# A change to a kernel

A Trainium2 kernel in raw Bass. Each change is traced through the code before it is run; then its result is given, and at the end why.

## The inputs

From the reference program:

~~~python
D_MODEL = 1024
BATCH = 1
SEQ = 256
DEPTH = 2
GRID_W = 64
CTX_LEN = 256
N_MIXERS = 2
GLA_HEADS = 4
GLA_DK = D_MODEL // 2
GLA_DV = D_MODEL
GLA_DK_HEAD = GLA_DK // GLA_HEADS
GLA_DV_HEAD = GLA_DV // GLA_HEADS
GLA_LOW_RANK = 16
GLA_GATE_NORM = 16.0
GLA_CHUNK = 64
ROPE_BASE = 10000.0
NA_HEADS = 16
NA_HEAD_DIM = D_MODEL // NA_HEADS
NA_KH = 8
NA_KW = 16
D_FF = 2816
CONV_W = 3
EPS = 1e-6
DEPTH_2 = 1
N_META = 16
D_MIX = D_MODEL
D_HYENA = D_MIX // 2
D_HGRN = D_MIX - D_HYENA
HYENA_ORDER = 2
SHORT_CONV = 3
FILTER_EMB = 33
FILTER_BANDS = (FILTER_EMB - 1) // 2
FILTER_HIDDEN = 64
DECAY_TARGET = 1e-2
FAST_DECAY_PCT = 0.3
SLOW_DECAY_PCT = 1.5
HGRN_HEAD_DIM = 128
HGRN_HEADS = D_HGRN // HGRN_HEAD_DIM
CHUNK = 64
N_GROUPS = 8
EXPERTS_PER_GROUP = 8
N_EXPERTS = N_GROUPS * EXPERTS_PER_GROUP
TOP_K = 2
D_EXPERT = D_MODEL // 2
MOE_BLOCK = 128
D_HYENA_PROJ = (HYENA_ORDER + 1) * D_HYENA
D_HGRN_PROJ = 5 * D_HGRN
D_IN_PROJ = D_HYENA_PROJ + D_HGRN_PROJ
def setup_inputs(seed=0):
    out = dict(first_inputs(seed))
    for name, value in second_inputs(seed + 1).items():
        if name != "x":
            out[name + "_2"] = value
    return out
def setup_inputs(seed=0):
    import zlib
    import numpy as np
    out = dict(_drawn_inputs(seed))
    spreads = {}
    factors = {'norm1_g': 3.395,
     'norm2_g': 3.411,
     'ffn_conv_b': 3.646,
     'gla_a_b': 3.18,
     'gla_norm_g': 5.121,
     'na_rpb': 7.567,
     'conv_b_2': 2.674,
     'filt_freq_2': 6.135,
     'hyena_norm_2': 5.34,
     'lb_fwd_2': 8.0,
     'lb_bwd_2': 8.0,
     'hgrn_norm_2': 6.954,
     'norm_mix_2': 3.166,
     'norm_ffn_2': 4.088,
     'norm_final_2': 5.642}
    for name, (base, spread) in spreads.items():
        noise = np.random.default_rng([zlib.crc32(name.encode()), seed]).standard_normal(out[name].shape)
        drawn = base * np.exp(spread * noise) if base else spread * noise
        out[name] = __import__('jax').numpy.asarray(drawn.astype(out[name].dtype))
    for name, factor in factors.items():
        out[name] = (out[name] * factor).astype(out[name].dtype)
    return out
~~~

## The kernel

This version passes the check below. Parts that the changes do not touch are left out, as marked.

~~~python
from contextlib import ExitStack
import numpy as np
import concourse.bass as bass
from concourse import mybir
F32 = mybir.dt.float32
F32R = mybir.dt.float32r
I32 = mybir.dt.int32
U32 = mybir.dt.uint32
ALU = mybir.AluOpType
ACT = mybir.ActivationFunctionType
AX_X = mybir.AxisListType.X
P = 128
D = 1024
DC = D // P
NT = 256
TT = 512
D_FF = 2816
FC = D_FF // P
HEADS = 4
# ... lines 20 to 22 left out
N_META = 16
T2 = N_META + NT
NFFT = 2 * T2
NF = T2 + 1
HY = 512
HC = HY // P
EMB, HID = 33, 64
NE, NG, EPG = 64, 8, 8
DE = 512
# ... lines 32 to 34 left out
WIN = 32
GE = P // 32
NGRP = NE // GE
EXTRA = (2 * NT - 1) // WIN
MIDDLE = NGRP // 2
KEY = 512
NSLOT = 8
# ... lines 42 to 47 stand in the diff
TTILE = [(0, 128), (128, 128), (256, T2 - 256)]
LATE_T = T2 - 32
# ... lines 50 to 61 left out
KA_N = 4 * 128
KG = {"perm": (0, 128), "cos": (128, 256), "sin": (384, 256), "scan": (640, 512)}
# ... lines 64 to 69 stand in the diff
ADA_AT = [ADA_EARLY + sum(ADA_BATCH[:b]) for b in range(len(ADA_BATCH) + 1)]
def first_block_slabs():
    out = []
    def add(kind, layer, index, kc, w, free, slot, after=None):
# ... lines 74 to 93 left out
    def cycled(kind, frees, order=None):
        wide(kind, [slot() for _ in frees], frees, order)
    ffn(0)
    cycled("na_w_qkv", [("na_q_mm", 4), ("na_q_mm", 8), ("na_k_mm", 4), ("na_k_mm", 8), ("na_v_mm", 8), ("na_v_mm", 16)])
    cycled("na_w_out", [("proj_mm", 12), ("proj_mm", 16)])
# ... lines 99 to 105 stand in the diff
    with ctx:
        def sb(name, shape, dt=F32):
# ... lines 108 to 116 left out
        S = Sems()
        pb = [ctx.enter_context(nc.psum_tensor(f"bank{i}", [P, 512], F32)) for i in range(8)]
# ... lines 119 to 122 left out
        sq = sb("sq", [P, 2, TT])
# ... lines 124 to 127 left out
        one1 = sb("one1", [P, P])
        eps = sb("eps", [P, 1])
# ... lines 130 to 136 left out
        def carve(start=0, tensor=None, limit=None):
            at = [start]
            flat = arena if tensor is None else tensor
            def take(*shape):
                n = int(np.prod(shape))
                v = flat[:, at[0]:at[0] + n]
                at[0] += n
                assert at[0] <= (limit or AW), (at[0], AW)
                if len(shape) == 2:
                    v = v.rearrange("p (a b) -> p a b", b=shape[1])
                if len(shape) == 3:
                    v = v.rearrange("p (a b c) -> p a b c", b=shape[1], c=shape[2])
                return v
            take.at = at
            return take
# ... lines 152 to 154 left out
        ident = ka[:, 0:128]
        in_chunk = [ka[:, 128:256], ka[:, 256:384]]
        striu = ka[:, 384:512]
# ... lines 158 to 193 left out
        def half(w, k):
# ... lines 195 to 220 left out
        zT = xflat[:, 0:DC * NT].rearrange("p (a b) -> p a b", b=NT)
# ... lines 222 to 225 left out
        y_cat, hy_u = t(DC, T2), t(12, T2)
# ... lines 227 to 234 left out
        t0 = carve(0)
# ... lines 236 to 248 left out
        u_tok, yf = t(3, HY), t(6, HY)
        t = carve()
        r_lg, r_t1, r_t2 = t(2, NG + NE), t(2, NE), t(2, NE)
        r_sm, r_oh, r_M = t(20, 2), t(6, 16), t(3, 2, NE)
        r_cnt, r_key, r_gate, r_kg, r_kx = t(7, NE), t(2, 2), t(2, 2), t(2, 2), t(2, 2)
        r_off, r_tab, r_cur, r_T = t(EXTRA), t(EXTRA + 1), t(1), t(4, P)
        assert t.at[0] <= DC * T2
        t = carve(DC * T2)
        z_tok, r_h2 = t(2, D), t(2, D)
        e_xw, y_at = t(2, DC, P), t.at[0]
        y_g = t(2, D)
# ... lines 260 to 269 stand in the diff
        place, place_r, landed, free, owner, count = [], [], [], [], {}, {}
        slot_of = [x[6] for x in slabs]
        for n, (_, _, _, kc, w, f, s, after) in enumerate(slabs):
# ... lines 273 to 294 left out
        e_slot = [arena[:, slot_at[0]:slot_at[0] + 4096], arena[:, slot_at[1]:slot_at[1] + 4096], ring[spec_ring[0]][:, :], hflat,
                  ring[spec_ring[1]][:, :], xflat, ring[out2_ring[0]][:, :], ring[out2_ring[1]][:, :]]
        ones_flat = ones[:, :, :].rearrange("p a b -> p (a b)")
        NINTH = NSLOT
# ... lines 299 to 306 stand in the diff
        block = ctx.enter_context(nc.Block())
# ... lines 308 to 326 left out
        seen = [0, 0]
# ... lines 328 to 341 left out
        def _(sp):
            sp.dma_start(xT[:, :, :], d["xT"].rearrange("p (c t) -> p c t", t=TT)).then_inc(S["xT_in"], 16)
            for n in range(len(slabs)):
                if free[n]:
                    sp.wait_ge(S[free[n][0]], free[n][1])
                if n == out2_slab:
                    sp.wait_ge(S["spec_mm"], 10)
                kc, w = slabs[n][3:5]
                sp.dma_start(place[n], d["slabs"][n, :, 0:kc * w].rearrange("p (c n) -> p c n", n=w)).then_inc(S[landed[n][0]], 16)
            weights = (d["w_gate_2"], d["w_up_2"], d["w_down_2"])
# ... lines 352 to 361 stand in the diff
                if n < NSLOT:
# ... lines 363 to 369 stand in the diff
            sp.wait_ge(S["tables"], 1)
            table = r_tab.bitcast(I32)
            n_extra = sp.value_load(table[0:1, EXTRA:EXTRA + 1], min_val=0, max_val=EXTRA)
            with sp.Fori(0, EXTRA) as j:
                with sp.If(j < n_extra):
                    e = sp.value_load(table[0:1, bass.ds(j, 1)], min_val=0, max_val=NE - 1)
                    sp.wait_ge(S["gu_mm"], GE * MIDDLE)
                    sp.wait_ge(S["down_mm"], GE * MIDDLE)
                    sp.wait_ge(S["x_done"], j + 1)
                    for part in range(3):
                        v = weights[part][bass.ds(e, 1), :, :].rearrange("o p n -> p (o n)")
                        sp.dma_start(e_slot[part], v).then_inc(S["x_in"], 16)
            sp.wait_ge(S["x_done"], n_extra + 1)
            for n in range(3 * GE * MIDDLE, 3 * NE):
                load(n)
            sp.wait_ge(S["out_set"], 1)
            sp.dma_start(out[0:P, :], r_h2[:, 0, :]).then_inc(S["stored"], 16)
            sp.wait_ge(S["stored"], 32)
        @block.gpsimd
        def _(pool):
            for i, n in ((0, 1024), (3, 512)):
                pool.memset(ones[:, i, :], 1.0 / n).then_inc(S["ones_set"], 1)
            pool.memset(one1[:, :], 1.0).then_inc(S["ones_set"], 1)
            pool.memset(ada_sc, 0.0).then_inc(S["zeroed"], 1)
            pool.memset(eps[:, :], EPS).then_inc(S["ones_set"], 1)
# ... lines 395 to 405 left out
                        pool.tensor_tensor(total, sq[:, q0 % 2, 0:T], sq[:, (q0 + 1) % 2, 0:T], ALU.add).then_inc(S["sq_used"], 2)
                    else:
                        pool.wait_ge(S["sq_used"], q0 + c)
                        pool.tensor_tensor(total, total, sq[:, (q0 + c) % 2, 0:T], ALU.add).then_inc(S["sq_used"], 1)
# ... lines 410 to 442 left out
            pool.wait_ge(S["sq_used"], norms["hyena"][0])
# ... lines 444 to 452 left out
            pool.wait_ge(S["o_mm"], A_O + HEADS)
# ... lines 454 to 459 stand in the diff
            def got(n):
                pe.wait_ge(S[landed[n][0]], landed[n][1])
                return place[n]
            def norm_chunk(name, c, chunks, bank, T, n):
# ... lines 464 to 467 left out
                mm(pb[bank][:, 0:T], ON[n], sq[:, (q0 + c) % 2, 0:T], start=c == 0, stop=c == chunks - 1).then_inc(S["sq_used"], 1)
# ... lines 469 to 471 left out
            def residual_norm(name, m, T):
                if m == DC - 1:
                    T = TT if name == "fin" else T
                    pe.wait_ge(S["sq_used"], norms[name][0] + DC - 1)
# ... lines 476 to 529 left out
            def ada_products(g, bank, o):
                w = got(ada_slab(g))
                for c in range(DC):
                    for j in range(4):
                        last = mm(bank[32 * j:32 * j + 32, o:o + P], ada_sc[:, c, :], w[:, c, P * j:P * j + P], start=c == 0, stop=c == DC - 1,
                                  skip_group_check=True)
# ... lines 536 to 687 left out
            for m in range(GLA_AHEAD):
                w = got(FIRST["gla_out"] + m // 4)
                for k in range(6):
                    mm(pb[m][:, :], w[:, k, 128 * (m % 4):128 * (m % 4) + 128], g_qk[:, 4 * (k % 2) + k // 2, :], start=k == 0, stop=False,
                       skip_group_check=True)
# ... lines 693 to 697 left out
            for m in range(DC):
# ... lines 699 to 701 left out
                for k in range(6 if m < GLA_AHEAD else 0, DC):
                    last = mm(pb[m % GLA_AHEAD][:, :], w[:, k, 128 * (m % 4):128 * (m % 4) + 128], g_qk[:, 4 * (k % 2) + k // 2, :], start=k == 0, stop=k == DC - 1,
                              skip_group_check=True)
# ... lines 705 to 747 left out
            def na_out(j):
# ... lines 749 to 758 left out
                for a in range(2):
                    last = mm(pb[j % 2][64 * a:64 * a + 64, 128:256], n_rs[:, (2 * j + a) % 6, 1:2].to_broadcast([P, 64]), ident, start=True, stop=True,
                              skip_group_check=True)
# ... lines 762 to 840 left out
            def head_scores(h):
# ... lines 842 to 846 left out
                for dr in range(2):
                    for tt in range(2):
                        o, t0 = P * (2 * dr + tt), P * tt
# ... lines 850 to 860 left out
                for dr in range(2):
                    for tt in range(2):
                        o, t0 = P * (2 * dr + tt), N_META + P * tt
# ... lines 864 to 874 left out
            def head_out(h):
# ... lines 876 to 881 left out
                for tt in range(2):
# ... lines 883 to 886 left out
                    for i, (c, dr, st) in enumerate(terms):
                        r0 = CH * (c % 2)
                        last = mm(bank[r0:r0 + CH, o:o + P], qe3[:, dr, CH * c:CH * c + CH], q_S[:, st, :], start=False, stop=i == len(terms) - 1,
                                  skip_group_check=True)
# ... lines 891 to 905 left out
            def spectrum(g):
# ... lines 907 to 912 left out
                for a, kt in enumerate(order):
                    r = 32 * (g % 4) if i < 4 else 0
                    rows = slice(r, r + 32) if kt == 2 else slice(0, P)
                    if i < 4:
                        last = mm(bank[:, :], dft_w(i, kt, r0=r), (f_hs if i < 2 else f_hd)[rows, od, kt, :], start=a == 0, stop=a == 2,
                                  skip_group_check=True)
# ... lines 919 to 966 left out
            for od in range(2):
                turn_b, dft_b, inv_b = HY_BANKS[od]
                for c in range(HC):
# ... lines 970 to 975 left out
                    for r in range(4):
                        last = mm(pb[turn_b[2]][32 * r:32 * r + 32, 128 * c:128 * c + 128], hy_u[:, c, LATE_T:T2], ident, start=True, stop=True,
                                  skip_group_check=True)
# ... lines 979 to 981 left out
                def late_tokens():
                    if not od:
                        pe.wait_ge(S["kd_cp"], A_KD + HEADS + 2)
                    for r, (i, ri) in enumerate(FOUR):
                        mm(pb[dft_b[i][ri]][:, :], dft_w(2 * ri + i, 2, r0=32 * r), u_tok[32 * r:32 * r + 32, 2, :], start=True, stop=False,
                           skip_group_check=True)
                def transform(i):
                    if i == 2:
                        pe.wait_ge(S["yf"], 3 * od + 1)
# ... lines 991 to 998 left out
                def back(i):
                    pe.wait_ge(S["yf"], 3 * od + i + 1)
                    m, tiles = (TAIL_M, (4,)) if i == 2 else (P, (i, 2 + i))
                    for c in range(HC):
                        if c == HC - 1 and i == 0 and not od:
                            pe.wait_ge(S["kd_cp"], A_KD + 2 * HEADS)
                        for n in tiles:
                            last = mm(pb[inv_b[c]][:, 0:T2], yf[0:m, n, 128 * c:128 * c + 128], w_inv[0:m, n, :], start=n == 0, stop=n == 4)
                        if i == 2:
                            last.then_inc(S["idft_mm"], 1)
# ... lines 1009 to 1014 left out
                back(1)
# ... lines 1016 to 1063 stand in the diff
                    for i in range(2):
                        last = mm(pb[6 + hf][:, P * c:P * c + n], r_h2[:, i, 512 * hf + P * c:512 * hf + P * c + P], r_S[:, buf, i, 0:n],
                                  start=i == 0, stop=i == 1, skip_group_check=True)
                return last
            def sgt_turn(buf, n):
# ... lines 1069 to 1079 stand in the diff
                    last = pe.transpose(pb[2][:, 64 * a:64 * a + 64], e_hid[0:64, b, P * a:P * a + P], ident[0:64, 0:64])
                return last
# ... lines 1082 to 1085 left out
            def down(b, w):
                for a in range(2):
                    for half_ in range(2):
                        for q in range(4):
                            last = mm(pb[3 + b][32 * q:32 * q + 32, 0:256], e_hT[:, b, 64 * a + 32 * half_:64 * a + 32 * half_ + 32],
                                      w(2 * half_ + a, q), start=a + half_ == 0, stop=a + half_ == 2, skip_group_check=True)
                return last
            def combine_mm(buf, k, n):
# ... lines 1094 to 1106 stand in the diff
                    pe.wait_ge(S["z_add"], 4 * (g - 1))
                gather_mm(g % 2, hf, P).then_inc(S["xw_mm"], 1)
            def slots_turned(g):
                pe.wait_ge(S["S_set"], 2 * g + 2)
# ... lines 1111 to 1123 left out
            def expert(e):
                g, j, b = e // GE, e % GE, e % 2
                if j == 0 or e == 1:
                    pe.wait_ge(S["xw_cp0"], g + 1 + min(e, 1))
# ... lines 1128 to 1134 stand in the diff
                    gather(0, 1)
                    slots_turned(0)
# ... lines 1137 to 1188 left out
        def _(act):
# ... lines 1190 to 1195 left out
            def A(out, in_, func, **kw):
                if func in TABLE_OF:
                    tables(TABLE_OF[func])
                return act.activation(out, in_, func, **kw)
# ... lines 1200 to 1223 left out
                    A(o, b, func, **({} if scale is None else {"scale": scale(u)})).then_inc(S[evsem], 1)
# ... lines 1225 to 1302 left out
            def ffn(l, T):
                for i in range(FC):
# ... lines 1305 to 1314 left out
                    A(f_t1[:, i % 4, 0:T], pb[2 * i % 6][:, 0:T], ACT.Identity, bias=col("fcb", FC * l + i),
                      scale=col("fcw", (3 * l + 1) * FC + i)).then_inc(S["ffn_mid"], 1)
# ... lines 1317 to 1575 left out
            for h in range(HEADS):
                act.wait_ge(S["kd_tr"], A_KD + HEADS + 2 * (h // 2) + 2)
                o = 256 * (h % 2)
                A(y_cat[:, HC + h, N_META:T2], pb[6 + h // 2][:, o:o + 256], ACT.Copy, scale=col("hgn", h)).then_inc(S["kd_cp"], 1)
            for od in range(2):
                for i in range(3):
# ... lines 1582 to 1586 left out
                    A(u_tok[:, i, :], pb[HY_BANKS[od][0][i]][:, :], ACT.Copy).then_inc(S["u_cp"], 1)
# ... lines 1588 to 1611 stand in the diff
            def hidden_turned(b):
                return A(e_hT[:, b, :], pb[2][:, 0:P], ACT.Copy)
# ... lines 1614 to 1620 stand in the diff
                    act.wait_ge(S["comb_mm"], 4 * (g - 1))
                A(r_SgT[:, g % 2, :], pb[5][:, 0:256], ACT.Copy).then_inc(S["sgt_cp"], 1)
            def expert(e):
# ... lines 1624 to 1641 left out
                    act.wait_ge(S["comb_mm"], 4 * (g - 1))
# ... lines 1643 to 1650 stand in the diff
            n_extra = act.value_load(r_tab.bitcast(I32)[0:1, EXTRA:EXTRA + 1], min_val=0, max_val=EXTRA)
# ... lines 1652 to 1657 left out
            for e in range(GE * MIDDLE, NE):
                expert(e)
            tables(LOG_EXP)
# ... lines 1661 to 1669 stand in the diff
            act.wait_ge(S["stored"], 32)
        @block.vector
        def _(dve):
            steps = [0]
            w_count = [0]
            def step(ins):
                steps[0] += 1
                ins.then_inc(S["dve_step"], 1)
                dve.wait_ge(S["dve_step"], steps[0])
            TTn, STT, TS = dve.tensor_tensor, dve.scalar_tensor_tensor, dve.tensor_scalar
# ... lines 1680 to 1682 left out
            def norm_mod(name, k, T):
# ... lines 1684 to 1687 left out
                dve.sem_inc(S["norm_done"], 1)
# ... lines 1689 to 2121 left out
            for od in range(2):
                for i in range(3):
                    m = TAIL_F if i == 2 else P
                    dve.wait_ge(S["dft_mm"], 3 * od + i + 1)
                    if od + i:
                        dve.wait_ge(S["yf"], 3 * od + i)
# ... lines 2128 to 2130 left out
                    if od == 1 and i == 0:
                        dve.wait_ge(S["idft_mm"], HC)
# ... lines 2133 to 2145 left out
                    TTn(yi, t0_, t1_, ALU.add).then_inc(S["yf"], 1)
                for c in range(HC):
                    dve.wait_ge(S["idft_mm"], HC * od + c + 1)
# ... lines 2149 to 2151 left out
                    step(STT(out=v, in0=v, scalar=col("skip", HC * od + c), in1=pb[HY_BANKS[od][2][c]][:, 0:T2], op0=ALU.mult, op1=ALU.add))
# ... lines 2153 to 2175 stand in the diff
            gl = r_lg[:, :, 0:NG]
            def b8(x):
                return x.unsqueeze(2).to_broadcast([P, 2, 8])
# ... lines 2179 to 2192 left out
            def by_expert(k, o):
                return TTn(r_M[:, k, :, :].rearrange("p t (g e) -> p t g e", e=8), oh[0].unsqueeze(3).to_broadcast([P, 2, 8, 8]),
                           o.unsqueeze(2).to_broadcast([P, 2, 8, 8]), ALU.mult)
            by_expert(2, oh[3]).then_inc(S["route_M"], 1)
            by_expert(0, oh[1])
# ... lines 2198 to 2212 stand in the diff
                step(dve.reciprocal(sm[6], sm[5]))
                step(TTn(oh[5], oh[5], b8(sm[6]), ALU.mult))
# ... lines 2215 to 2217 left out
                step(TTn(sm[11], sm[7], sm[9], ALU.add))
                step(dve.reciprocal(sm[12], sm[11]))
# ... lines 2220 to 2231 stand in the diff
                    TS(r_Sg[:, buf, i, 0:n], iota[:, 0:n], kk[:, 0, i:i + 1], r_gate[:, 0, i:i + 1], ALU.is_equal, ALU.mult)
                    last = TS(r_T[:, 2 + i, 0:n], iota[:, 0:n], kk[:, 1, i:i + 1], r_gate[:, 1, i:i + 1], ALU.is_equal, ALU.mult)
                step(last)
                return TTn(r_Sg[:, buf, :, 0:n], r_Sg[:, buf, :, 0:n], r_T[:, 2:4, 0:n], ALU.add)
            def chosen(g):
                dve.wait_ge(S["S_set"], 2 * g)
                step(TS(r_kg, r_key, -float(KEY * GE * g), None, ALU.add))
                if g >= 2:
                    dve.wait_ge(S["xw_mm"], 2 * g)
                    dve.wait_ge(S["sgt_mm"], g - 1)
                choose(g % 2, P, r_kg).then_inc(S["S_set"], 1)
                weigh(g % 2, P, r_kg).then_inc(S["S_set"], 1)
# ... lines 2244 to 2250 stand in the diff
                i, hf = k // 2, k % 2
                z = z_tok[:, i, 512 * hf:512 * hf + 512]
# ... lines 2253 to 2279 left out
            def expert(e):
# ... lines 2281 to 2295 left out
                if j == 0 and g >= 2:
# ... lines 2297 to 2308 stand in the diff
                if e == 1:
# ... lines 2310 to 2312 left out
                if e - 2 == EXTRA:
                    dve.sem_inc(S["tables"], 1)
            added(MIDDLE - 1)
            n_extra = dve.value_load(r_tab.bitcast(I32)[0:1, EXTRA:EXTRA + 1], min_val=0, max_val=EXTRA)
            with dve.Fori(0, EXTRA) as j:
                with dve.If(j < n_extra):
# ... lines 2319 to 2322 left out
                    TS(r_kx, r_key, r_cur, None, ALU.subtract).then_inc(S["x_dve"], 1)
                    dve.wait_ge(S["x_dve"], 7 * j + X_KEY)
                    for i in range(2):
                        TS(r_S[:, 1, i, 0:WIN], iota[:, 0:WIN], r_kx[:, 0, i:i + 1], None, ALU.is_equal).then_inc(S["x_one"], 1)
                        TS(r_T[:, i, 0:WIN], iota[:, 0:WIN], r_kx[:, 1, i:i + 1], None, ALU.is_equal).then_inc(S["x_one"], 1)
                        TS(r_Sg[:, 1, i, 0:WIN], iota[:, 0:WIN], r_kx[:, 0, i:i + 1], r_gate[:, 0, i:i + 1], ALU.is_equal, ALU.mult).then_inc(S["x_one"], 1)
                        TS(r_T[:, 2 + i, 0:WIN], iota[:, 0:WIN], r_kx[:, 1, i:i + 1], r_gate[:, 1, i:i + 1], ALU.is_equal, ALU.mult).then_inc(S["x_one"], 1)
                    dve.wait_ge(S["x_one"], 8 * j + 8)
                    TTn(r_S[:, 1, :, 0:WIN], r_S[:, 1, :, 0:WIN], r_T[:, 0:2, 0:WIN], ALU.add)
# ... lines 2332 to 2338 stand in the diff
                    dve.wait_ge(S["x_pe"], 8 * j + X_DOWN)
                    for q in range(4):
                        last = dve.tensor_copy(y_g[0:WIN, 1, 256 * q:256 * q + 256], pb[4][32 * q:32 * q + WIN, 0:256])
# ... lines 2342 to 2350 left out
            for e in range(GE * MIDDLE, NE):
# ... lines 2352 to 2360 stand in the diff
        return np.pad(a, ((0, 0), (0, P - n)))
    parts = {"c2": np.stack([np.reshape(i["c"], (DC, P)), np.reshape(i["c_ctx"], (DC, P))], 1), "n1": i["norm1_g"], "n2": i["norm2_g"],
# ... lines 2363 to 2366 left out
    return np.ascontiguousarray(np.concatenate([c(parts[n], HID if n in ("fb1", "fb2", "ffr") else P) for n, _ in COLS]).T)
# ... lines 2368 to 2376 left out
def constants():
# ... lines 2378 to 2388 left out
    half = P // 2
# ... lines 2390 to 2436 left out
def kernel(**inputs):
# ... lines 2438 to 2443 left out
    w1 = np.asarray(i["gla_a_w1"][0], np.float32)
# ... lines 2445 to 2451 stand in the diff
        a[n] = i[n][0]
# ... lines 2453 to 2461 left out
~~~

## The check

Each version is built for the chip and then run in the instruction-level simulator with its race detector on. The run must end, and the outputs must be finite and agree with the reference within bounds. A version can fail by a data race, a semaphore race, a deadlock, NaN or inf, wrong values, a read of memory that it has not written, or a refusal by the build. The simulator fills memory that was never written with NaN and refuses most reads of bytes that still belong to an earlier tile.

## Change 1, to the kernel above

~~~diff
--- before.py
+++ after.py
@@ -42,6 +42,9 @@
 X_OFF, X_KEY, X_SET, X_XW, X_HID, X_Y, X_Z = range(1, 8)
 X_GATHER, X_GU, X_TURN, X_DOWN = range(1, 5)
 EPS = 1e-6
+Z_LOGITS, Z_TURNED, Z_RANKS, Z_COUNTS, GU_HALF = 2 * DC - 1, 2 * DC + 1, 2 * DC + 2, 2 * DC + 3, 2 * DC + 4
+def Z_ROWS(c):
+    return 2 * c
 LOG_EXP = "natural_log_exp_and_others"
 GATE_NORM = 16.0
 FT = [(0, 128), (128, 128), (256, NF - 256)]
@@ -64,6 +67,7 @@
 KG_N = 1152
 KR = {"desc": (0, 8), "eio": (8, NE), "iota": (8 + NE, P)}
 KR_N = 8 + NE + P
+KN_N = 256 + DC + D
 ADA_N = 6 * D // 512
 ADA_EARLY = 4
 ADA_BATCH = [2, 3, 3, 3, 3, 2, 2, 2]
@@ -99,7 +103,7 @@
     ffn(1)
     cycled("w_in_2", [("hy_mm", 4), ("hy_mm", 8), ("hy_mm", 12), ("hg_mm", 4), ("hg_mm", 8), ("hg_mm", 12), ("hg_v_mm", 6), ("hg_v_mm", 10)],
            [0, 1, 2, 4, 5, 3, 6, 7])
-    cycled("w_out_2", [("proj_mm", 19), ("proj_mm", 20)])
+    cycled("w_out_2", [("proj_mm", 20), ("proj_mm", 24)])
     return out
 def build(nc, d, out):
     ctx = ExitStack()
@@ -260,10 +264,14 @@
         r_S, r_Sg, r_SgT = t(2, 2, P), t(2, 2, P), t(2, 2 * P)
         e_sg, e_hid, e_hT = t(2, 256), t(2, 256), t(2, P)
         n_acc, n_rstd = t(2, 4), t(2, 2)
-        r_h2T = carve(y_at)(DC, NT)
+        z_ch = carve(y_at)(DC, NT)
+        first_xw = [e_xw[:, 0, :, 0:32].rearrange("p (q a) n -> p a q n", a=2)[:, a, :, :] for a in range(2)]
+        first_rows = e_xw[:, 1, 0:2, :].rearrange("p c n -> p (c n)")
+        sq_out = [x.rearrange("p a b -> p (a b)") for x in (e_sg, e_hid)]
         slot_at = [t.at[0], t.at[0] + 4096]
         t = carve(t.at[0] + 2 * 4096)
-        kr, wr, gains, late_free = t(KR_N), t(DC, NG + NE), t(2, D), t(512)
+        kr, wr, gains, late_free = t(KR_N), t(DC, NG + NE), t(KN_N), t(512)
+        gain_rows, gain_cols, gain_out = gains[:, 0:256], gains[:, 256:256 + DC], gains[:, 256 + DC:KN_N]
         def slot(n):
             return ring[n][:, :]
         slabs = first_block_slabs()
@@ -299,8 +307,8 @@
         ninth = [sq[:, 0, :], sq[:, 1, :], rstd[:, :], ones_flat, cols[:, 0:512], late_free, y_g[:, 1, 0:512], y_g[:, 1, 512:1024]]
         def slot_and_use(n):
             return (n, 1) if n < NSLOT else ((n - 1) % NSLOT, (n - 1) // NSLOT + 1)
-        first_free = [("gate_y", 6 * HEADS), ("gate_y", 6 * HEADS), ("yf", 6), ("idft_mm", 2 * HC), ("idft_mm", 2 * HC), ("z_mm", 4),
-                      ("proj_mm", 19), ("proj_mm", 20)]
+        first_free = [("gate_y", 6 * HEADS), ("gate_y", 6 * HEADS), ("yf", 6), ("idft_mm", 2 * HC), ("idft_mm", 2 * HC), ("route_pool", 2),
+                      ("proj_mm", 20), ("proj_mm", 24)]
         e_ring = {2: spec_ring[0], 4: spec_ring[1], 6: out2_ring[0], 7: out2_ring[1]}
         e_in = [(f"slab_in{e_ring[i]}", count[e_ring[i]]) if i in e_ring else (f"expert_in{i}", 0) for i in range(NSLOT)]
         sems = S
@@ -352,10 +360,9 @@
             def load(n):
                 if n == NINTH:
                     sp.wait_ge(S["hyena_y"], HC)
-                    sp.wait_ge(S["n_act"], 4)
                     for i, home in enumerate(ninth):
                         if i == 6:
-                            sp.wait_ge(S["h2_tr"], 5)
+                            sp.wait_ge(S["z_pe"], Z_ROWS(DC))
                         sp.dma_start(home, weights[n % 3][n // 3, :, 512 * i:512 * i + 512]).then_inc(S["xT_in"], 16)
                     return
                 s, use = slot_and_use(n)
@@ -363,7 +370,13 @@
                     sp.wait_ge(S[first_free[n][0]], first_free[n][1])
                 else:
                     o = n - NSLOT - (1 if n <= 2 * NSLOT else 0)
+                    if o == 0:
+                        sp.wait_ge(S["z_pe"], GU_HALF)
+                        sp.dma_start(e_slot[s][:, 0:2048], weights[n % 3][n // 3, :, 0:2048]).then_inc(S[e_in[s][0]], 16)
                     sp.wait_ge(S["gu_mm" if o % 3 < 2 else "down_mm"], o // 3 + 1)
+                    if o == 0:
+                        sp.dma_start(e_slot[s][:, 2048:4096], weights[n % 3][n // 3, :, 2048:4096]).then_inc(S[e_in[s][0]], 16)
+                        return
                 sp.dma_start(e_slot[s], weights[n % 3][n // 3, :, :]).then_inc(S[e_in[s][0]], 16)
             for n in range(3 * GE * MIDDLE):
                 load(n)
@@ -454,6 +467,10 @@
             pool.dma_start(kr, d["k_route"]).then_inc(S["route_in"], 16)
             pool.dma_start(wr, d["w_route"].rearrange("(c p) n -> p c n", p=P)).then_inc(S["route_in"], 16)
             pool.dma_start(gains, d["k_gains"]).then_inc(S["route_in"], 16)
+            pool.wait_ge(S["route_in"], 48)
+            pool.tensor_tensor(wr, wr, gain_cols.unsqueeze(2).to_broadcast([P, DC, NG + NE]), ALU.mult).then_inc(S["route_pool"], 1)
+            pool.wait_ge(S["idft_mm"], 2 * HC)
+            pool.tensor_copy(z_ch, zT).then_inc(S["route_pool"], 1)
         @block.tensor
         def _(pe):
             mm = pe.matmul
@@ -1016,48 +1033,51 @@
                 back(2)
             w2 = [got(FIRST["out2"] + hf) for hf in range(2)]
             TH = [(i, hf) for i in range(2) for hf in range(2)]
-            def residual_and_scan(b):
-                i, hf = TH[b]
-                t0 = N_META + P * i
-                for c in range(4):
-                    last = mm(pb[b][:, P * c:P * c + P], zT[:, 4 * hf + c, P * i:P * i + P], ident, start=c == 0, stop=False, skip_group_check=True)
-                last.then_inc(S["z_mm"], 1)
-                for k in range(4, DC):
-                    mm(pb[b][:, :], y_cat[:, k, t0:t0 + P], w2[hf][:, k, :], start=False, stop=False, skip_group_check=True)
-            residual_and_scan(0)
+            z_rows = [[pb[4], pb[7]], [pb[5], pb[1]]]
+            def channels(ct, ks):
+                o = NT * (ct % 2)
+                for k in ks:
+                    if ks[0] == 0 and ct == 0:
+                        pe.wait_ge(S["hyena_y"], k + 1)
+                    last = mm(pb[ct // 2][:, o:o + NT], w2[ct // 4][:, k, P * (ct % 4):P * (ct % 4) + P], y_cat[:, k, N_META:T2],
+                              start=k == 4 and ct % 2 == 0, stop=k == 3, skip_group_check=True)
+                return last
+            def logits_and_rows(c):
+                pe.wait_ge(S["z_set"], c + 1)
+                mm(pb[6][0:NG + NE, 0:NT], wr[:, c, :], z_ch[:, c, :], start=c == 0, stop=c == DC - 1, skip_group_check=True).then_inc(S["z_pe"], 1)
+                for i in range(2):
+                    last = pe.transpose(z_rows[i][c // 4][:, P * (c % 4):P * (c % 4) + P], z_ch[:, c, P * i:P * i + P], ident)
+                last.then_inc(S["z_pe"], 1)
+            for ct in range(2):
+                channels(ct, range(4, DC))
             norm_sum("hyena", HC, 3, T2, 512)
-            for b in range(1, 4):
-                if b == 3:
+            for ct in range(2, DC):
+                if ct == 6:
                     pe.wait_ge(S["rstd_ready"], norms["hyena"][1] + 1)
-                residual_and_scan(b)
-            pe.wait_ge(S["hyena_y"], HC)
-            for b, (i, hf) in enumerate(TH):
-                t0 = N_META + P * i
-                for k in range(4):
-                    last = mm(pb[b][:, :], y_cat[:, k, t0:t0 + P], w2[hf][:, k, :], start=False, stop=k == 3, skip_group_check=True)
-                last.then_inc(S["proj_mm"], 1)
-            for b, (i, hf) in enumerate(TH):
-                pe.wait_ge(S["h2_set"], b + 6)
-                for c in range(4):
-                    last = pe.transpose(pb[4 + b][:, P * c:P * c + P], r_h2[:, i, 512 * hf + P * c:512 * hf + P * c + P], ident)
-                last.then_inc(S["h2_tr"], 1)
-            pe.wait_ge(S["route_in"], 48)
+                channels(ct, range(4, DC))
+            for ct in range(DC):
+                channels(ct, range(4)).then_inc(S["proj_mm"], 1)
+                if ct == 1:
+                    pe.wait_ge(S["route_pool"], 1)
+                if ct >= 3 and ct % 2:
+                    logits_and_rows(ct - 3)
+                    logits_and_rows(ct - 2)
+            for c in range(DC - 2, DC):
+                logits_and_rows(c)
+            pe.wait_ge(S["n_act"], 4)
             for i in range(2):
-                pe.wait_ge(S["h2T_act"], i + 1)
-                pe.wait_ge(S["h2T_dve"], i + 1)
-                for c in range(DC):
-                    last = mm(pb[0][:, 72 * i:72 * i + 72], r_h2T[:, c, P * i:P * i + P], wr[:, c, :], start=c == 0, stop=c == DC - 1)
-            last.then_inc(S["h2_tr"], 1)
+                last = pe.transpose(pb[6][:, 256 + 72 * i:256 + 72 * i + 72], r_T[0:NG + NE, i, :], ident[0:NG + NE, 0:NG + NE])
+            last.then_inc(S["z_pe"], 1)
             pe.wait_ge(S["route_M"], 1)
-            mm(pb[1][:, 0:128].rearrange("p (t e) -> p t e", e=NE), striu, r_M[:, 2, :, :], start=True, stop=False, skip_group_check=True)
-            mm(pb[1][:, 64:128], one1[:, :], r_M[:, 2, 0, :], start=False, stop=True, skip_group_check=True).then_inc(S["h2_tr"], 1)
+            mm(pb[0][:, 0:128].rearrange("p (t e) -> p t e", e=NE), striu, r_M[:, 2, :, :], start=True, stop=False, skip_group_check=True)
+            mm(pb[0][:, 64:128], one1[:, :], r_M[:, 2, 0, :], start=False, stop=True, skip_group_check=True).then_inc(S["z_pe"], 1)
             for j in range(2):
-                last = mm(pb[2][:, 0:64], one1[:, :], r_M[:, 2, j, :], start=j == 0, stop=j == 1)
-            last.then_inc(S["h2_tr"], 1)
+                last = mm(pb[2][:, 0:64], one1[:, :], r_M[:, 2, j, :], start=j == 0, stop=j == 1, skip_group_check=True)
+            last.then_inc(S["z_pe"], 1)
             def arrived(n):
                 s, use = slot_and_use(n)
                 name, before = e_in[s]
-                pe.wait_ge(S[name], before + 16 * use)
+                pe.wait_ge(S[name], before + 16 * (use + (s == 0 and use > 1)))
                 return e_slot[s]
             def gather_mm(buf, hf, n):
                 for c in range(4):
@@ -1069,11 +1089,13 @@
                 for i in range(2):
                     last = pe.transpose(pb[5][0:n, P * i:P * i + P], r_Sg[:, buf, i, 0:n], ident)
                 return last
-            def gate_up(b, x, w):
+            def gate_up(b, x, w, half=False):
                 for c in range(DC):
                     for q in range(4):
                         last = mm(pb[b][32 * q:32 * q + 32, 0:256], x[:, c, :], w[q // 2][:, c, 256 * (q % 2):256 * (q % 2) + 256],
                                   start=c == 0, stop=c == DC - 1, skip_group_check=True)
+                    if half and c == DC // 2 - 1:
+                        last.then_inc(S["z_pe"], 1)
                 return last
             def hid_turn(b):
                 for a in range(2):
@@ -1094,13 +1116,18 @@
                 i, hf = TH[k]
                 return mm(pb[(5, 6, 7, 5)[k]][:, :], r_SgT[0:n, buf, P * i:P * i + P], y_g[0:n, buf, 512 * hf:512 * hf + 512], start=True, stop=True)
             def gather_first():
-                pe.wait_ge(S["S_set"], 1)
-                for hf in range(2):
-                    for c in range(4):
-                        for i in range(2):
-                            last = mm(pb[3 + hf][:, P * c:P * c + 32], r_h2[:, i, 512 * hf + P * c:512 * hf + P * c + P], r_S[:, 0, i, 0:32],
-                                      start=i == 0, stop=i == 1, skip_group_check=True)
-                    last.then_inc(S["xw_mm"], 1)
+                pe.wait_ge(S["z_set"], DC + 1)
+                pe.wait_ge(S["h2_set"], 4)
+                for i in range(2):
+                    for q in range(4):
+                        last = mm(pb[3][32 * q:32 * q + 32, 0:256], r_S[:, 0, i, 0:32], r_h2[:, i, 256 * q:256 * q + 256], start=i == 0, stop=i == 1,
+                                  skip_group_check=True)
+                last.then_inc(S["xw_mm"], 1)
+                pe.wait_ge(S["z_set"], DC + 2)
+                for a in range(2):
+                    last = pe.transpose(pb[6 - 3 * a][:, 256:256 + P], first_rows[:, P * a:P * a + P], ident)
+                last.then_inc(S["xw_mm"], 1)
+                pe.wait_ge(S["n_act"], 13)
             def gather(g, hf):
                 pe.wait_ge(S["S_set"], 2 * g + 1)
                 if g >= 2:
@@ -1128,7 +1155,7 @@
                     pe.wait_ge(S["xw_cp1"], g + 1 + min(e, 1))
                 if e >= 2:
                     pe.wait_ge(S["hid"], e - 1)
-                gate_up(b, e_xw[:, g % 2, :, 32 * j:32 * j + 32], [arrived(3 * e + part).rearrange("p (c n) -> p c n", n=DE) for part in range(2)])\
+                gate_up(b, e_xw[:, g % 2, :, 32 * j:32 * j + 32], [arrived(3 * e + part).rearrange("p (c n) -> p c n", n=DE) for part in range(2)], e == 0)\
                     .then_inc(S["gu_mm"], 1)
                 if e == 0:
                     gather(0, 0)
@@ -1588,24 +1615,35 @@
             squares("hyena", HC, lambda c: hy_u[:, c, :], ("hy_z", HC, 1))
             root_factor("hyena", HC, 3, T2)
             tables(LOG_EXP)
-            for b in range(4):
-                i, hf = b // 2, b % 2
-                act.wait_ge(S["h2_set"], b + 1)
-                if b == 0:
-                    act.wait_ge(S["sq_used"], seen[0])
-                if b >= 2:
-                    act.wait_ge(S["n_act"], b - 1)
-                A(sq[:, hf, :], z_tok[:, i, 512 * hf:512 * hf + 512], ACT.Square, accum_out=n_acc[:, 0, b:b + 1]).then_inc(S["n_act"], 1)
-            act.wait_ge(S["h2_set"], 5)
-            A(n_rstd[:, 0, :], n_rstd[:, 0, :], ACT.Ln, bias=eps[:, 0:1], scale=1.0 / D).then_inc(S["n_act"], 1)
-            act.wait_ge(S["n_act"], 5)
+            z_rows = [[pb[4], pb[7]], [pb[5], pb[1]]]
+            def row_squares(hf):
+                for i in range(2):
+                    A(sq_out[i], z_rows[i][hf][:, :], ACT.Square, accum_out=n_acc[:, 0, 2 * hf + i:2 * hf + i + 1]).then_inc(S["n_act"], 1)
+            act.wait_ge(S["z_pe"], Z_ROWS(4))
+            row_squares(0)
+            act.wait_ge(S["n_act"], 2)
+            A(n_acc[:, 1, 0:2], n_acc[:, 0, 0:2], ACT.Identity, bias=eps[:, 0:1], scale=1.0 / D).then_inc(S["n_act"], 1)
+            act.wait_ge(S["z_pe"], Z_LOGITS)
+            A(r_T[0:NG + NE, 0:2, :], pb[6][0:NG + NE, 0:NT].rearrange("p (a n) -> p a n", n=P), ACT.Copy).then_inc(S["n_act"], 1)
+            act.wait_ge(S["z_pe"], Z_ROWS(DC))
+            row_squares(1)
+            act.wait_ge(S["n_act"], 6)
+            for i in range(2):
+                A(n_rstd[:, 0, i:i + 1], n_acc[:, 0, 2 + i:3 + i], ACT.Ln, bias=n_acc[:, 1, i:i + 1], scale=1.0 / D).then_inc(S["n_act"], 1)
+            act.wait_ge(S["n_act"], 8)
             A(n_rstd[:, 0, :], n_rstd[:, 0, :], ACT.Exp, scale=-0.5).then_inc(S["n_act"], 1)
+            act.wait_ge(S["n_act"], 9)
             for i in range(2):
-                act.wait_ge(S["h2_tr"], 2 * i + 1)
-                A(r_h2T[:, 0:4, P * i:P * i + P], pb[4 + 2 * i][:, :].rearrange("p (c n) -> p c n", n=P), ACT.Copy).then_inc(S["h2T_act"], 1)
+                for hf in range(2):
+                    A(r_h2[:, i, 512 * hf:512 * hf + 512], z_rows[i][hf][:, :], ACT.Copy, scale=n_rstd[:, 0, i:i + 1]).then_inc(S["h2_set"], 1)
             for i in range(2):
-                act.wait_ge(S["r_diff"], i + 1)
-                A(r_oh[:, 4 + i, :], r_oh[:, 4 + i, :], ACT.Exp).then_inc(S["r_exp"], 1)
+                for hf in range(2):
+                    A(z_tok[:, i, 512 * hf:512 * hf + 512], z_rows[i][hf][:, :], ACT.Copy).then_inc(S["n_act"], 1)
+            act.wait_ge(S["r_diff"], 2)
+            for k in range(2):
+                for i in range(2):
+                    v = r_oh[:, 4 + k, 8 * i:8 * i + 8]
+                    A(v, v, ACT.Exp, scale=n_rstd[:, 0, i:i + 1]).then_inc(S["r_exp"], 1)
             tables(ACT.Silu)
             def silu(b):
                 return A(e_sg[0:64, b, :], pb[b][0:64, 0:256], ACT.Silu)
@@ -1614,7 +1652,9 @@
             def gathered(g):
                 act.wait_ge(S["xw_mm"], 2 * g + 3)
                 n0 = 0 if g else 32
-                A(e_xw[:, g % 2, 0:4, n0:P], pb[6][:, :].rearrange("p (c n) -> p c n", n=P)[:, :, n0:P], ACT.Copy).then_inc(S["xw_cp0"], 1)
+                for c in range(4):
+                    last = A(e_xw[:, g % 2, c, n0:P], pb[6][:, P * c + n0:P * c + P], ACT.Copy, scale=gain_cols[:, c:c + 1])
+                last.then_inc(S["xw_cp0"], 1)
             def slots_turned(g):
                 act.wait_ge(S["sgt_mm"], g + 1)
                 if g >= 2:
@@ -1643,8 +1683,8 @@
                 for q in range(2):
                     A(y_g[32 * j:32 * j + 32, g % 2, 256 * q:256 * q + 256], pb[3 + b][32 * q:32 * q + 32, 0:256], ACT.Copy).then_inc(S["y_act"], 1)
             act.sem_inc(S["x_done"], 1)
-            act.wait_ge(S["xw_mm"], 1)
-            A(e_xw[:, 0, 0:4, 0:32], pb[3][:, :].rearrange("p (c n) -> p c n", n=P)[:, :, 0:32], ACT.Copy).then_inc(S["xw_cp0"], 1)
+            act.wait_ge(S["xw_mm"], 2)
+            A(first_xw[0], pb[6][:, 256:256 + P].rearrange("p (q n) -> p q n", n=32), ACT.Copy).then_inc(S["xw_cp0"], 1)
             for e in range(GE * MIDDLE):
                 expert(e)
             act.wait_ge(S["tables"], 1)
@@ -1661,9 +1701,9 @@
             for i in range(2):
                 act.wait_ge(S["z_add"], 4 * NGRP - 2 + 2 * i)
                 A(r_h2[:, i, :], z_tok[:, i, :], ACT.Square, accum_out=n_acc[:, 1, i:i + 1]).then_inc(S["n_act"], 1)
-                act.wait_ge(S["n_act"], 7 + 3 * i)
+                act.wait_ge(S["n_act"], 14 + 3 * i)
                 A(n_rstd[:, 1, i:i + 1], n_acc[:, 1, i:i + 1], ACT.Ln, bias=eps[:, 0:1], scale=1.0 / D).then_inc(S["n_act"], 1)
-                act.wait_ge(S["n_act"], 8 + 3 * i)
+                act.wait_ge(S["n_act"], 15 + 3 * i)
                 A(n_rstd[:, 1, i:i + 1], n_rstd[:, 1, i:i + 1], ACT.Exp, scale=-0.5).then_inc(S["n_act"], 1)
             act.wait_ge(S["out_set"], 2)
             act.dma_start(out[P:2 * P, :], r_h2[:, 1, :]).then_inc(S["stored"], 16)
@@ -2153,23 +2193,14 @@
                     TTn(v, v, hy_u[:, 4 * (od + 1) + c, :], ALU.mult).then_inc(S["hy_z"], 1)
             dve.wait_ge(S["hy_z"], 2 * HC)
             norm_plain("hyena", T2, HC, lambda c: y_cat[:, c, :], lambda c: hy_u[:, c, :], lambda c: col("hyn", c), "hyena_y")
-            for b in range(4):
-                i, hf = b // 2, b % 2
-                dve.wait_ge(S["proj_mm"], 2 * DC + b + 1)
-                dve.tensor_copy(z_tok[:, i, 512 * hf:512 * hf + 512], pb[b][:, :]).then_inc(S["h2_set"], 1)
-            dve.wait_ge(S["n_act"], 4)
-            TTn(n_rstd[:, 0, :], n_acc[:, 0, 0:4:2], n_acc[:, 0, 1:4:2], ALU.add).then_inc(S["h2_set"], 1)
+            dve.wait_ge(S["route_pool"], 2)
+            for ct in range(DC):
+                dve.wait_ge(S["proj_mm"], 2 * DC + ct + 2 - ct % 2)
+                v = z_ch[:, ct, :]
+                TTn(v, v, pb[ct // 2][:, NT * (ct % 2):NT * (ct % 2) + NT], ALU.add).then_inc(S["z_set"], 1)
             dve.wait_ge(S["route_in"], 48)
-            dve.wait_ge(S["n_act"], 6)
-            for b in range(4):
-                i, o = b // 2, 512 * (b % 2)
-                STT(out=r_h2[:, i, o:o + 512], in0=z_tok[:, i, o:o + 512], scalar=n_rstd[:, 0, i:i + 1], in1=gains[:, 0, o:o + 512],
-                    op0=ALU.mult, op1=ALU.mult).then_inc(S["h2_set"], 1)
-            for i in range(2):
-                dve.wait_ge(S["h2_tr"], 2 * i + 2)
-                dve.tensor_copy(r_h2T[:, 4:8, P * i:P * i + P], pb[5 + 2 * i][:, :].rearrange("p (c n) -> p c n", n=P)).then_inc(S["h2T_dve"], 1)
-            dve.wait_ge(S["h2_tr"], 5)
-            step(dve.tensor_copy(r_lg, pb[0][:, 0:144].rearrange("p (t e) -> p t e", e=NG + NE)))
+            dve.wait_ge(S["z_pe"], Z_TURNED)
+            step(dve.tensor_copy(r_lg, pb[6][:, 256:400].rearrange("p (t e) -> p t e", e=NG + NE)))
             desc = kr[:, 0:8].unsqueeze(1).to_broadcast([P, 2, 8])
             sm = [r_sm[:, i, :] for i in range(20)]
             oh = [r_oh[:, i, :].rearrange("p (t e) -> p t e", e=8) for i in range(6)]
@@ -2198,15 +2229,15 @@
             step(by_expert(1, oh[2]))
             TTn(oh[4], gl, b8(sm[0]), ALU.subtract).then_inc(S["r_diff"], 1)
             TTn(oh[5], oh[5], b8(sm[4]), ALU.subtract).then_inc(S["r_diff"], 1)
-            dve.wait_ge(S["h2_tr"], 6)
+            dve.wait_ge(S["z_pe"], Z_RANKS)
             eio, iota = kr[:, 8:8 + NE], kr[:, 8 + NE:8 + NE + P]
-            step(TTn(r_t2, pb[1][:, 0:128].rearrange("p (t e) -> p t e", e=NE), eio.unsqueeze(1).to_broadcast([P, 2, NE]), ALU.add))
+            step(TTn(r_t2, pb[0][:, 0:128].rearrange("p (t e) -> p t e", e=NE), eio.unsqueeze(1).to_broadcast([P, 2, NE]), ALU.add))
             ranks = r_T[:, 0:2, :].rearrange("p k (t e) -> p k t e", e=NE)
             step(TTn(ranks, r_t2.unsqueeze(1).to_broadcast([P, 2, 2, NE]), r_M[:, 0:2, :, :], ALU.mult))
             step(dve.tensor_reduce(r_key, ranks, AX_X, ALU.add))
             cnt = r_cnt[:, 0, :]
             def gates():
-                dve.wait_ge(S["r_exp"], 2)
+                dve.wait_ge(S["r_exp"], 4)
                 step(dve.tensor_reduce(sm[2], oh[4], AX_X, ALU.add))
                 step(dve.reciprocal(sm[3], sm[2]))
                 step(dve.tensor_reduce(sm[5], oh[5], AX_X, ALU.add))
@@ -2220,12 +2251,12 @@
                 step(TTn(sm[12], sm[12], sm[3], ALU.mult))
                 step(TTn(r_gate[:, 0, :], sm[12], sm[7], ALU.mult))
                 step(TTn(r_gate[:, 1, :], sm[12], sm[9], ALU.mult))
-            def choose(buf, n, kk):
+            def choose(buf, n, kk, n0=0):
                 for i in range(2):
-                    last = TS(r_T[:, i, 0:n], iota[:, 0:n], kk[:, 1, i:i + 1], None, ALU.is_equal)
+                    last = TS(r_T[:, i, n0:n], iota[:, n0:n], kk[:, 1, i:i + 1], None, ALU.is_equal)
                 step(last)
                 for i in range(2):
-                    last = STT(out=r_S[:, buf, i, 0:n], in0=iota[:, 0:n], scalar=kk[:, 0, i:i + 1], in1=r_T[:, i, 0:n], op0=ALU.is_equal, op1=ALU.add)
+                    last = STT(out=r_S[:, buf, i, n0:n], in0=iota[:, n0:n], scalar=kk[:, 0, i:i + 1], in1=r_T[:, i, n0:n], op0=ALU.is_equal, op1=ALU.add)
                 return last
             def weigh(buf, n, kk):
                 for i in range(2):
@@ -2244,7 +2275,8 @@
             def gathered(g):
                 dve.wait_ge(S["xw_mm"], 2 * g + 4)
                 n0 = 0 if g else 32
-                dve.tensor_copy(e_xw[:, g % 2, 4:8, n0:P], pb[7][:, :].rearrange("p (c n) -> p c n", n=P)[:, :, n0:P]).then_inc(S["xw_cp1"], 1)
+                TTn(e_xw[:, g % 2, 4:8, n0:P], pb[7][:, :].rearrange("p (c n) -> p c n", n=P)[:, :, n0:P],
+                    gain_cols[:, 4:8].unsqueeze(2).to_broadcast([P, 4, P - n0]), ALU.mult).then_inc(S["xw_cp1"], 1)
             def hidden(b):
                 return TTn(e_hid[0:64, b, :], e_sg[0:64, b, :], pb[b][64:128, 0:256], ALU.mult)
             def combined(k):
@@ -2297,12 +2329,16 @@
                     dve.wait_ge(S["comb_mm"], 4 * (g - 1))
                 for q in range(2, 4):
                     dve.tensor_copy(y_g[32 * j:32 * j + 32, g % 2, 256 * q:256 * q + 256], pb[3 + b][32 * q:32 * q + 32, 0:256]).then_inc(S["y_dve"], 1)
-            choose(0, P, r_key).then_inc(S["S_set"], 1)
+            choose(0, 32, r_key).then_inc(S["z_set"], 1)
+            step(choose(0, P, r_key, 32))
+            dve.sem_inc(S["S_set"], 1)
+            dve.wait_ge(S["xw_mm"], 1)
+            TTn(first_rows, pb[3][:, 0:256], gain_rows, ALU.mult).then_inc(S["z_set"], 1)
             dve.wait_ge(S["xw_mm"], 2)
-            dve.tensor_copy(e_xw[:, 0, 4:8, 0:32], pb[4][:, :].rearrange("p (c n) -> p c n", n=P)[:, :, 0:32]).then_inc(S["xw_cp1"], 1)
+            dve.tensor_copy(first_xw[1], pb[3][:, 256:256 + P].rearrange("p (q n) -> p q n", n=32)).then_inc(S["xw_cp1"], 1)
             gates()
             weigh(0, P, r_key).then_inc(S["S_set"], 1)
-            dve.wait_ge(S["h2_tr"], 7)
+            dve.wait_ge(S["z_pe"], Z_COUNTS)
             step(dve.tensor_copy(cnt, pb[2][:, 0:NE]))
             for e in range(GE * MIDDLE):
                 expert(e)
@@ -2332,7 +2368,8 @@
                     TTn(r_Sg[:, 1, :, 0:WIN], r_Sg[:, 1, :, 0:WIN], r_T[:, 2:4, 0:WIN], ALU.add).then_inc(S["x_dve"], 1)
                     dve.wait_ge(S["x_pe"], 8 * j + X_GATHER)
                     for hf in range(2):
-                        dve.tensor_copy(e_xw[:, 1, 4 * hf:4 * hf + 4, 0:WIN], pb[6 + hf][:, :].rearrange("p (c n) -> p c n", n=P)[:, :, 0:WIN])
+                        TTn(e_xw[:, 1, 4 * hf:4 * hf + 4, 0:WIN], pb[6 + hf][:, :].rearrange("p (c n) -> p c n", n=P)[:, :, 0:WIN],
+                            gain_cols[:, 4 * hf:4 * hf + 4].unsqueeze(2).to_broadcast([P, 4, WIN]), ALU.mult)
                     dve.tensor_copy(r_SgT[0:WIN, 1, :], pb[5][0:WIN, 0:256]).then_inc(S["x_dve"], 1)
                     dve.wait_ge(S["x_act"], 2 * j + 1)
                     hidden(1).then_inc(S["x_dve"], 1)
@@ -2352,9 +2389,9 @@
                 expert(e)
             added(NGRP - 1)
             for i in range(2):
-                dve.wait_ge(S["n_act"], 9 + 3 * i)
+                dve.wait_ge(S["n_act"], 16 + 3 * i)
                 dve.wait_ge(S["z_add"], 4 * NGRP - 2 + 2 * i)
-                STT(out=r_h2[:, i, :], in0=z_tok[:, i, :], scalar=n_rstd[:, 1, i:i + 1], in1=gains[:, 1, :], op0=ALU.mult, op1=ALU.mult).then_inc(S["out_set"], 1)
+                STT(out=r_h2[:, i, :], in0=z_tok[:, i, :], scalar=n_rstd[:, 1, i:i + 1], in1=gain_out, op0=ALU.mult, op1=ALU.mult).then_inc(S["out_set"], 1)
 def channel_columns(i):
     def c(a, n=P):
         a = np.asarray(a, np.float32).reshape(-1, n)
@@ -2445,7 +2482,8 @@
     a["gla_aw1"] = by_partition(np.concatenate([w1[0], np.zeros_like(w1[0]), w1[1]], 1)[None])[0]
     a["metaT"] = i["meta_tokens_2"].T
     a["cols"] = channel_columns(i)
-    a["k_gains"] = np.tile(np.stack([i["norm_ffn_2"][0], i["norm_final_2"]])[None], (P, 1, 1))
+    a["k_gains"] = np.concatenate([np.repeat(i["norm_ffn_2"][0].reshape(4, 256), 32, 0), i["norm_ffn_2"][0].reshape(DC, P).T,
+                                   np.tile(i["norm_final_2"][None], (P, 1))], 1)
     a["na_bias"] = bias_windows(i["na_rpb"][0])
     a["w_route"] = np.concatenate([i["w_router_group_2"][0], i["w_router_expert_2"][0].reshape(D, NE)], 1)
     for n in _FIRST:
~~~

### Trace

**Step 1, the hunks.**
- Constants for semaphore `z_pe`: Z_LOGITS 15, Z_TURNED 17, Z_RANKS 18, Z_COUNTS 19, GU_HALF 20. KN_N = 1288.
- `w_out_2` and `first_free` move to proj_mm 20 and 24. Slot 5 is freed by route_pool 2.
- Layout: `z_ch` aliases `y_g`, `first_rows` aliases e_xw[:,1], `sq_out` aliases e_sg and e_hid, and `gains` shrinks.
- SP: the ninth load changes its waits, and n=9 is loaded in two halves.
- Pool: wr is scaled by gain, and zT is copied to z_ch.
- PE: projection by channels in pb[0..3], logits in pb[6], rows in pb[4],[7],[5],[1], ranks in pb[0], and a new gather_first in pb[3] and pb[6].
- ACT: row squares, rstd, r_h2, z_tok, scaled Exp, scaled copies.
- DVE: z_set adds, r_lg from pb[6], split choose, scaled gathers.
- Host: a new k_gains.

**Step 2, space and host layout.** gains falls from 2048 to 1288 floats, so this carve of the arena shrinks. Row 32q+n of the first part holds gain 256q+j. Column c of the second holds gain 128c+p, which matches wr's "(c p) n -> p c n".

**Step 3, z_ch.** y_at = 2176+2048+2048+2048 = 8320, so z_ch covers 8320 to 10368. Can Pool overwrite live data there? It waits idft_mm 8, signalled by the last inverse products, so yf has been read. hy_u, if carved after y_cat from 0, ends at 5440. The carve lines between are left out. Slot 5 holds zT and is reloaded only after route_pool 2, which is the copy itself. wr is scaled after route_in 48, and PE waits route_pool 1 before any logits.

**Step 4, channel products.** ct=0, k=4 has start=True in pb[0][0:256]. ct=1, k=4 has start=False in 256:512, where the bits are clear, so it overwrites. The remaining k add onto that. The Trainium skill's PSUM page allows this idiom for disjoint columns. Pairs (2,3), (4,5), (6,7) repeat it in banks 1 to 3. Bank 3 holds the hyena sum, and ct==6 waits rstd_ready first. Banks 1 and 2 follow norm_sum, as the old residual groups did. Shapes: lhsT [128,128], rhs [128,256].

DVE waits 16+ct+2-ct%2: ct 0 and 1 give 18, ct 4 gives 22, ct 7 gives 24. Both halves are finished before either is read, so no bank collision arises. w2[0] ends at 20 and w2[1] at 24, matching first_free.

**Step 5, logits and rows.** After ct=3 come c=0,1; after 5, c=2,3; after 7, c=4,5; then 6,7. Does writing rows into pb[1] spoil channels 2 and 3? The first such write is c=4, behind z_set 5, so DVE has finished both reads. z_pe is 8 after c=3, 15 at the last logits product, 16 after the last rows. The transposes, ranks and counts then give 17, 18, 19. ACT's first squares read banks 4 and 5 while PE writes 3, 6, 7 and 1. The logits [72,256] are copied at 15 to r_T[0:72,0:2,:]. If r_T lies over y_cat, every channel product has been issued and completed by then, since matmuls complete in order. PE waits n_act 4 and turns [72,128] into [128,72] at pb[6][:,256:400].

**Step 6, n_act.** Squares 1,2; Identity 3; Copy 4; squares 5,6; Ln 7,8; Exp 9; z_tok copies 10 to 13. Columns: hf=0 fills 0,1 and hf=1 fills 2,3. Ln forms sum1/D + (sum0/D + eps), with waits 2 and 6 ahead of the readers. Rewriting sq_out is covered by wait 2. The closing norm needs 14,15,16 and then 17,18,19; the printed waits 14+3i, 15+3i and 16+3i agree. The Exp of the differences uses n_rstd after wait 9, and four r_exp increments meet gates' wait of 4. A positive row factor preserves maxima. Masking lines are left out.

**Step 7, ninth load.** The n_act wait is gone. Is sq still read or written? Squares now go to e_sg and e_hid, and hyena_y 4 follows rstd and therefore the last ones/sq product. y_g[:,1] waits z_pe 16, after every z_ch read. late_free, cols and rstd have no later printed reader.

**Step 8, gather_first.** z_set: eight adds, choose gives 9, first_rows gives 10. PE at 9 with h2_set 4 writes pb[3][32q..,0:256] with start per quadrant, so a clear touches only its own quadrant. DVE multiplies by gain_rows after xw_mm 1. Turned block a has column 32q+n for channel block 2q+a, exactly the "(q a)" split. Turn a=0 goes to pb[6], whose r_lg columns DVE has read; a=1 goes to pb[3] after z_set 10, so DVE's read is over. xw_mm reaches 2, leaving later 2g+3 and 2g+4 unchanged.

PE then waits n_act 13 before reusing banks 1, 4, 5 and 7. gather(0,0) writes pb[6] only after expert 0's wait on xw_cp0 1, which is ACT's read of pb[6]. first_rows is read before gathered(1) at xw_mm 5 or more. ACT reaches 13 with nothing needed beyond z_pe 16, so no cycle forms.

**Step 9, split choose.** Columns 0:32 are written first, then 32:128. step waits for the second before sem_inc on S_set, so the sequencer increment does not run ahead of the data. weigh makes it 2. The r_T overwrite follows Z_TURNED.

**Step 10, two-part load.** Only n=9 has o=0. gate_up for e==0 raises z_pe to 20 at c=3, the end of elements 0:2048 of slot 0; the second half waits gu_mm 1. Slot 0's semaphore: 16, then 32 and 48 in two parts. arrived asks 16 for use 1, 48 for use 2, 64 for use 3. The two DMAs share the semaphore, yet only their full sum is awaited, so the page's warning on partial counts does not bite.

**Step 11, gains elsewhere.** ACT scales c=0..3, DVE 4..7, and the extra path scales both halves by [P,4,32]. Each TTn has one PSUM input. r_h2 feeds no other printed consumer before the closing norm reuses it. z_tok from ACT reaches DVE's adds through PE's n_act 13 and comb_mm.

**Step 12, weighing.** No fault is established. The riskiest new access is PE's reuse of pb[1] for token rows, closed by `pe.wait_ge(S["z_set"], c + 1)`. The early z_ch write is next, closed by idft_mm 8 on the printed lines. Residual doubt lies in the unseen carve and masking lines. The forecast is that the version should pass.

Verdict before the run: it passes the check (chance of passing: 82 in 100).

### Result

The version passed the check. It also gave the right result on a Trainium2 chip.

## Why change 1 passed

A near version failed with a data race:

~~~text
PsumBankConflict: PSUM bank conflict (core 0): Activation READ(bank3) and the earlier DVE READ(bank3) both use PSUM bank 3, partitions 0-31, and nothing orders them: the earlier instruction is DVE instruction #998 and engine Activation is only synchronized with DVE instructions through #997.
Prior Instruction I-18369 : DVE TensorCopy wait:S[xw_mm]>=2 out=[dt.float32@s_arena_set+6400:[[25080, 128], [256, 4], [1, 32]]] in=[dt.float32@bank3_set+384:[[512, 128], [1, 128]]]  update:S[xw_cp1]++1
[cut]
~~~

From that version to this one (the hunks that bear on the fault; 4 others are left out):

~~~diff
--- before.py
+++ after.py
@@ -1126,5 +1126,5 @@
                 pe.wait_ge(S["z_set"], DC + 2)
                 for a in range(2):
-                    last = pe.transpose(pb[3][:, 256 + P * a:256 + P * a + P], first_rows[:, P * a:P * a + P], ident)
+                    last = pe.transpose(pb[6 - 3 * a][:, 256:256 + P], first_rows[:, P * a:P * a + P], ident)
                 last.then_inc(S["xw_mm"], 1)
                 pe.wait_ge(S["n_act"], 13)
@@ -1687,5 +1685,5 @@
             act.sem_inc(S["x_done"], 1)
             act.wait_ge(S["xw_mm"], 2)
-            A(first_xw[0], pb[3][:, 256:256 + P].rearrange("p (q n) -> p q n", n=32), ACT.Copy).then_inc(S["xw_cp0"], 1)
+            A(first_xw[0], pb[6][:, 256:256 + P].rearrange("p (q n) -> p q n", n=32), ACT.Copy).then_inc(S["xw_cp0"], 1)
             for e in range(GE * MIDDLE):
                 expert(e)
@@ -2338,5 +2336,5 @@
             TTn(first_rows, pb[3][:, 0:256], gain_rows, ALU.mult).then_inc(S["z_set"], 1)
             dve.wait_ge(S["xw_mm"], 2)
-            dve.tensor_copy(first_xw[1], pb[3][:, 256 + P:512].rearrange("p (q n) -> p q n", n=32)).then_inc(S["xw_cp1"], 1)
+            dve.tensor_copy(first_xw[1], pb[3][:, 256:256 + P].rearrange("p (q n) -> p q n", n=32)).then_inc(S["xw_cp1"], 1)
             gates()
             weigh(0, P, r_key).then_inc(S["S_set"], 1)
~~~

The easiest place to break is the first gather's second turn. After `xw_mm` 2, ACT and DVE each copy one half into `e_xw`. Both wait only on PE, so nothing orders one copy against the other.

The line that keeps this right is `pe.transpose(pb[6 - 3 * a][:, 256:256 + P], ...)`. It puts a=0 in bank 6, which only ACT reads, and a=1 in bank 3, which only DVE reads.

The near version put both halves in `pb[3]`, at columns 256 and 384. Its message names an Activation READ and a DVE READ of bank 3. The DVE TensorCopy waits `S[xw_mm]>=2` and reads `bank3_set+384`, which is `pb[3][:, 256 + P:512]`. The Activation's instruction line is cut, so its being `A(first_xw[0], pb[3]...)` is likely.

The deciding rule comes from the message and the PSUM page: two engines on one bank and quadrant need an order, even for two reads of disjoint columns.

Bank 6 is free at that point. DVE copied `r_lg` out before `z_set` 9, and `gather(0, 0)` follows expert 0's wait for `xw_cp0` 1. Bank 3's earlier columns were read before `z_set` 10.

The near version's `start=k == 4` for both halves of a bank would also clear the even group's bits in mid-sum, by the PSUM page. The message does not show that fault.

The trace in hindsight. The forecast was right. Step 8 decided it: it put turn a=0 in `pb[6]`, named ACT as its reader, and put a=1 in `pb[3]`. It never stated that ACT and DVE are unordered after `xw_mm` 2, which is what the split banks are for. Step 12 ranked the reuse of `pb[1]` as riskiest instead; that reuse is closed, but the near failure lay elsewhere. Step 4 correctly closed the even-only start flag, and step 10 the 48 awaited on slot 0.



Step 3 on the unseen carve and step 6 on the unseen masking rested on left-out lines. The pass settles both doubts for this check, and the stated chip result supports them.

To carry over. When a change moves PSUM results that two engines copy out after the same PE count, check that the copies use different banks or quadrants or are ordered; disjoint columns of one bank and quadrant, even only read, are not enough.
